# A change to a kernel

A Trainium2 kernel in Tile. Each change is traced through the code before it is run; then its result is given, and at the end why.

## The inputs

From the reference program:

~~~python
D_MODEL = 1024
BATCH = 1
SEQ = 512
DEPTH = 2
GRID_W = 64
CTX_LEN = 256
N_RET_HEADS = 4
RET_HEAD_DIM = 128
N_GLA_HEADS = 4
GLA_KEY_DIM = 64
GLA_VAL_DIM = 128
GLA_GATE_RANK = 16
GLA_GATE_NORM = 16.0
D_FF = 4 * D_MODEL
CHUNK = 64
ROPE_BASE = 10000.0
LN2 = 0.6931471805599453
EPS = 1e-6
RET_W = N_RET_HEADS * RET_HEAD_DIM
GLA_K = N_GLA_HEADS * GLA_KEY_DIM
GLA_V = N_GLA_HEADS * GLA_VAL_DIM
MIX_W = RET_W + GLA_V
IN_SPLITS = (RET_W, RET_W, RET_W, RET_W, GLA_K, GLA_K, GLA_V, GLA_V, GLA_GATE_RANK, GLA_GATE_RANK)
IN_W = 4 * RET_W + 2 * GLA_K + 2 * GLA_V + 2 * GLA_GATE_RANK
kernel_name = 'hybrid_retention_gla_dit_block'
_drawn_inputs = setup_inputs
def setup_inputs(seed: int = 0) -> dict:
    key = jax.random.key(seed)
    ks = jax.random.split(key, 17)
    f32 = jnp.float32
    def nrm(k, shape, s):
        return jax.random.normal(k, shape, f32) * s
    heads = jnp.arange(N_RET_HEADS, dtype=f32)
    base = jnp.stack([-(5.0 + heads) * LN2, -(5.5 + heads) * LN2], axis=0)
    ret_decay = base[None] + nrm(ks[8], (DEPTH, 2, N_RET_HEADS), 0.01)
    return {
        'x': nrm(ks[0], (BATCH, SEQ, D_MODEL), 1.0),
        'c': nrm(ks[1], (BATCH, D_MODEL), 1.0),
        'ctx': nrm(ks[2], (BATCH, CTX_LEN, D_MODEL), 1.0),
        'c_ctx': nrm(ks[3], (D_MODEL,), 1.0),
        'ada_w': nrm(ks[4], (DEPTH, D_MODEL, 6 * D_MODEL), 0.5 * D_MODEL ** -0.5),
        'ada_b': nrm(ks[5], (DEPTH, 6 * D_MODEL), 0.02),
        'norm1_g': 1.0 + nrm(ks[6], (DEPTH, D_MODEL), 0.02),
        'w_in': nrm(ks[7], (DEPTH, D_MODEL, IN_W), D_MODEL ** -0.5),
        'ret_decay': ret_decay,
        'gla_gate_up': nrm(ks[9], (DEPTH, 2, GLA_GATE_RANK, GLA_K), GLA_GATE_RANK ** -0.5),
        'gla_gate_b': nrm(ks[10], (DEPTH, 2, GLA_K), 0.1),
        'gla_norm_g': 1.0 + nrm(ks[11], (DEPTH, GLA_VAL_DIM), 0.02),
        'w_out': nrm(ks[12], (DEPTH, MIX_W, D_MODEL), MIX_W ** -0.5),
        'norm2_g': 1.0 + nrm(ks[13], (DEPTH, D_MODEL), 0.02),
        'w_mlp1': nrm(ks[14], (DEPTH, D_MODEL, D_FF), D_MODEL ** -0.5),
        'w_mlp2': nrm(ks[15], (DEPTH, D_FF, D_MODEL), D_FF ** -0.5),
        'final_g': 1.0 + nrm(ks[16], (D_MODEL,), 0.02),
    }
def setup_inputs(seed=0):
    import zlib
    import numpy as np
    out = dict(_drawn_inputs(seed))
    spreads = {}
    factors = {'norm1_g': 5.214,
     'gla_gate_b': 6.107,
     'gla_norm_g': 8.0,
     'norm2_g': 4.362,
     'final_g': 2.843}
    for name, (base, spread) in spreads.items():
        noise = np.random.default_rng([zlib.crc32(name.encode()), seed]).standard_normal(out[name].shape)
        drawn = base * np.exp(spread * noise) if base else spread * noise
        out[name] = jnp.asarray(drawn.astype(out[name].dtype))
    for name, factor in factors.items():
        out[name] = (out[name] * factor).astype(out[name].dtype)
    return out
~~~

## The kernel

This version passes the check below. Parts that the changes do not touch are left out, as marked.

~~~python
from contextlib import ExitStack
import numpy as np
import concourse.bass as bass
import concourse.tile as tile
from concourse import mybir
from concourse._compat import with_exitstack
F32 = mybir.dt.float32
F32R = mybir.dt.float32r
U8 = mybir.dt.uint8
AF = mybir.ActivationFunctionType
ALU = mybir.AluOpType
AX = mybir.AxisListType
P = 128
D = 1024
KK = D // P
LAT, CTX = 512, 256
T = LAT + CTX
NCH = T // P
DEPTH = 2
NH = 4
FF = 4096
EPS = 1e-6
GATE_NORM = 16.0
RET_SCALE = 128 ** -0.5
GLA_SCALE = 64 ** -0.5
UFF = 512
UT = UFF // P
NU = FF // UFF
WCOL = 1024
NSLOT = 36
NSPL = 6
NRAW = 4
AHEAD = 4
class Item:
    def __init__(self, name, fn, slabs=(), deps=(), ahead=AHEAD):
        self.name, self.fn, self.slabs, self.deps, self.ahead = name, fn, list(slabs), list(deps), ahead
class Chains:
    WIDTH = 3
    def __init__(self):
        self.live, self.queued, self.todo = [], [], []
    def start(self, gen):
        self.live.append(Chain(gen))
        self.live[-1].step()
        return self.live[-1]
    def queue(self, gen):
        self.todo.append(Chain(gen))
        return self.todo[-1]
    def tick(self):
        for c in self.live + self.queued:
            c.step()
        self.live = [c for c in self.live if not c.done]
        self.queued = [c for c in self.queued if not c.done]
        if self.todo and len(self.queued) < self.WIDTH:
            self.queued.append(self.todo.pop(0))
            self.queued[-1].step()
    def flush(self):
        while self.todo or self.queued:
            self.tick()
    def finish(self, chain):
        while not chain.done:
            self.tick()
# ... lines 62 to 70 left out
class Act:
    def __init__(self, hi, lo):
        self.hi, self.lo, self.made = hi, lo, []
# ... lines 74 to 77 left out
SCHEDULE = """
vg0 g0A g2A g1A
vg1 g0B g1B g2B
vg2 g1C g2C g0C
vr0 g0qk g1qk
vr1 g0S g0K g1S
vr2 g0D g1K tabs
gq1 g1D g0O g3A
gk1 g1O g0N g3B
g2qk qa0 g1N g3C
qb0 g2S g2K g3qk
ka0 g3S g3K g2D
kb0 g3D g2O
qa1 g3O g2N r11
qb1 r12 g3N
ka1 r13 r01
kb1 r1N r02
g5 r03 r31
g1 r32 r0N y5
g6 r33 y1 r21
g0 r22 y6 r3N
g3 r23 y0
# ... lines 100 to 105 stand in the diff
def build(ctx: ExitStack, tc, a):
    nc = tc.nc
    nc.scalar.preload_act_table_set("natural_log_exp_and_others")
    ctx.enter_context(tc.manual_schedule())
    const = ctx.enter_context(tc.tile_pool(name="const", bufs=1))
    wraw = ctx.enter_context(tc.tile_pool(name="wraw", bufs=NRAW))
    wspl = ctx.enter_context(tc.tile_pool(name="wspl", bufs=NSPL))
    tp = ctx.enter_context(tc.tile_pool(name="tab", bufs=1))
    mp = ctx.enter_context(tc.tile_pool(name="mp", bufs=NSLOT))
    tmp_pool = ctx.enter_context(tc.tile_pool(name="tmp", bufs=6))
    sp = ctx.enter_context(tc.tile_pool(name="small", bufs=2))
    dram = ctx.enter_context(tc.tile_pool(name="dram", bufs=1, space=bass.MemoryType.DRAM))
    ps = ctx.enter_context(tc.tile_pool(name="ps", bufs=7, space=bass.MemoryType.PSUM))
    psa = ctx.enter_context(tc.tile_pool(name="psa", bufs=1, space=bass.MemoryType.PSUM))
    ch = Chains()
    def bank(name):
        return ps.tile([P, 512], F32, tag="ps", name=name)
    def work(name, dt=F32):
        return mp.tile([P, T], dt, tag="m", name=name)
# ... lines 125 to 134 left out
    ALLG = [(0, LAT), (LAT, T)]
# ... lines 136 to 152 left out
    xs = [work(f"x_{kk}") for kk in range(KK)]
    def load_x(t0, t1):
        for kk in range(KK):
# ... lines 156 to 159 left out
    nc.vector.memset(ones_d, 1.0 / D)
# ... lines 161 to 177 left out
    class Slab:
        def __init__(self, src, name, engine=nc.vector):
            self.src, self.name, self.engine = src, name, engine
        def load(self):
            self.raw = wraw.tile([P, WCOL], F32, tag="raw", name=f"raw_{self.name}")
            nc.sync.dma_start(self.raw, self.src)
        def split(self):
            self.hi = wspl.tile([P, WCOL], F32R, tag="hi", name=f"hi_{self.name}")
            self.lo = wspl.tile([P, WCOL], F32R, tag="lo", name=f"lo_{self.name}")
            nc.scalar.copy(self.hi, self.raw)
            self.engine.tensor_sub(self.lo, self.raw, f32(self.hi))
    class RankSlab(Slab):
        def split(self):
            self.hi = wspl.tile([P, WCOL], F32R, tag="hi", name=f"hi_{self.name}")
            nc.scalar.copy(self.hi, self.raw)
            c = [t.rearrange("p (k m) -> p k m", m=P)[:, :, 32:64] for t in (self.hi, self.raw, f32(self.hi))]
            nc.vector.tensor_sub(*c)
    mod = [const.tile([P, 2, 48], F32, name=f"mod{l}") for l in range(DEPTH)]
    def ada_finish(l, pt, tiles, n, fold=1):
# ... lines 197 to 201 left out
        tt = bank(f"adat_{l}_{tiles[0]}")
# ... lines 203 to 205 left out
        src = tt.rearrange("p (j c m) -> p j c m", j=4, c=4)
        for i in range(fold * len(tiles)):
            f = tiles[i % len(tiles)]
            dst = mod[l][:, :, f : f + n // P]
            nc.vector.tensor_tensor(
                dst, src[:, 0 : n // P, i, 0:2].rearrange("p j v -> p v j"),
                dst if i >= len(tiles) else rep(adab[:, l, f : f + n // P], 2), op=ALU.add,
            )
    def ada_step(state, l, g, kk):
        if kk == 0:
            state["pt"] = psa.tile([P, 512], F32, tag="psa", name=f"ada_{l}_{g}")
        pt = state["pt"]
        w = state.pop("w", None)
        if w is None:
# ... lines 220 to 225 left out
        if kk == KK - 1:
            state["end", l, g] = ch.start(ada_finish(l, pt, [16 * g + 4 * c for c in range(4)], 512))
    def ada_load(l, g, kk):
        ws = []
        for i in range(2):
            w = wraw.tile([P, WCOL], F32, tag="raw", name=f"adaw_{l}_{g}_{kk}_{i}")
            c0 = g * 2048 + i * WCOL
            nc.sync.dma_start(w, a["ada_w"][l, kk * P : (kk + 1) * P, c0 : c0 + WCOL])
            ws.append(w)
        return ws
# ... lines 236 to 239 left out
    def ada_next():
        if ada_queue:
            l, g, kk = ada_queue.pop(0)
# ... lines 243 to 245 left out
    def ada_drain(l, g):
        while any(q[:2] == (l, g) for q in ada_queue):
            ada_next()
        ch.finish(ada_state["end", l, g])
# ... lines 250 to 253 left out
    def ada_sums(l):
        acc = tp.tile([P, 2, WCOL], F32, tag="rtab", name=f"adaacc_{l}")
        todo = [(u, kk) for u in range(6) for kk in range(KK)]
        def load(i):
            u, kk = todo[i]
            w = wraw.tile([P, WCOL], F32, tag="raw", name=f"adaw_{l}_{u}_{kk}")
            nc.sync.dma_start(w, a["ada_w"][l, kk * P : (kk + 1) * P, u * WCOL : (u + 1) * WCOL])
            return w
        nxt = load(0)
        for i, (u, kk) in enumerate(todo):
            w, nxt = nxt, load(i + 1) if i + 1 < len(todo) else None
            for v in range(2):
                c = cs[:, kk, v : v + 1]
                if kk == 0:
                    nc.vector.tensor_scalar(acc[:, v], w, c, None, op0=ALU.mult)
                else:
                    nc.vector.scalar_tensor_tensor(acc[:, v], w, c, acc[:, v], op0=ALU.mult, op1=ALU.add)
            yield
            if kk == KK - 1:
                pt = psa.tile([P, 512], F32, tag="psa", name=f"ada_{l}_{u}")
                for v in range(2):
                    for c in range(4):
                        nc.tensor.matmul(
                            pt[32 * c : 32 * c + 32, 0:256], onehot[:, v], acc[:, v, 256 * c : 256 * c + 256],
                            start=(v == 0), stop=(v == 1),
                        )
                ada_state["end", l] = ch.start(ada_finish(l, pt, [8 * u + 2 * c for c in range(4)], 256))
                yield
    QF = 256
    quarter_w = {}
    def quarter_load(q):
        for i in range(KK // 2):
            if q % 2 == 0:
                w = wspl.tile([P, 2, 2, QF], F32, tag="lo", name=f"adaw0_{q}_{i}")
                ws = [w[:, 0], w[:, 1]]
            else:
                ws = [
                    work(f"adaw0_{q}_{i}_{k}")[:, 0 : 2 * QF].rearrange("p (s f) -> p s f", s=2) for k in range(2)
                ]
            for k in range(2):
                kk = 2 * i + k
                src = a["ada_w"][0, kk * P : (kk + 1) * P, 0:2048].rearrange("p (s q f) -> p s q f", s=2, f=QF)
                nc.sync.dma_start(ws[k], src[:, :, q])
                quarter_w[q, kk] = ws[k]
    def quarter(q, middle=None, end=None):
        pt = psa.tile([P, 512], F32, tag="psa", name=f"ada0_{q}")
        for k2 in range(KK // 2):
            if k2 == 2 and middle:
                middle()
            for c in range(4):
                kk = 2 * k2 + c // 2
                nc.tensor.matmul(
                    pt[32 * c : 32 * c + 32, 0:QF], cs[:, kk, :], quarter_w[q, kk][:, c % 2],
                    start=(k2 == 0), stop=(k2 == KK // 2 - 1),
                )
# ... lines 309 to 317 stand in the diff
    quarter_load(2)
    quarter_load(3)
    def run(plan):
        order, last = [], {}
        for i, it in enumerate(plan):
            for s in it.slabs:
                if s not in last:
                    order.append(s)
                last[s] = i
        loaded = ready = 0
        def advance(i, upto):
            nonlocal loaded, ready
            upto = min(upto, len(order))
            while ready < upto:
                if ready >= NSPL and last[order[ready - NSPL]] >= i:
                    break
                while loaded < min(ready + NRAW - 2, len(order)):
                    order[loaded].load()
                    loaded += 1
                order[ready].split()
                ready += 1
        need = 0
        for i, it in enumerate(plan):
            for s in it.slabs:
                need = max(need, order.index(s) + 1)
            advance(i, need + it.ahead)
            assert ready >= need, it.name
            it.fn()
            ch.tick()
            if it.slabs:
                advance(i + 1, need + AHEAD)
# ... lines 349 to 361 stand in the diff
            xh, xl = acts[k].hi[:, t0:t1], acts[k].lo[:, t0:t1]
            w = slice(c0 + k * P, c0 + k * P + P)
            if isinstance(slab, RankSlab):
# ... lines 365 to 371 stand in the diff
            self.name, self.ssum, self.out, self.sums, self.late = name, None, [None] * KK, [], []
        def square(self, kk, t0, t1, first):
            if self.ssum is None:
                self.ssum = work(f"ssum_{self.name}")
            x, ssum = xs[kk][:, t0:t1], self.ssum[:, t0:t1]
            if first:
                nc.scalar.activation(ssum, x, AF.Square)
                return
            sq = temp(f"sq_{self.name}_{kk}_{t0}")[:, 0 : t1 - t0]
            nc.scalar.activation(sq, x, AF.Square)
            yield
            nc.vector.tensor_add(ssum, ssum, sq)
        def add_square(self, *args):
            self.sums.append(ch.start(self.square(*args)))
        def late_square(self, kk, t0, t1):
            sq = temp(f"sq_{self.name}_{kk}_{t0}")[:, 0 : t1 - t0]
            nc.scalar.activation(sq, xs[kk][:, t0:t1], AF.Square)
            self.late.append(sq)
        def stat(self, t0, t1):
            for c in self.sums:
                ch.finish(c)
            pt = bank(f"st_{self.name}_{t0}")
# ... lines 394 to 407 left out
        def apply(self, kk, l, shift, v, t0, t1):
            hh, hl = self.out[kk].hi[:, t0:t1], self.out[kk].lo[:, t0:t1]
# ... lines 410 to 417 left out
        def apply_all(self, l, shift, v, t0, t1, ks=range(KK)):
            for kk in ks:
                if self.out[kk] is None:
                    self.out[kk] = Act(
                        work(f"hh_{self.name}_{kk}", F32R), work(f"hl_{self.name}_{kk}", F32R)
                    )
            for kk in ks:
                c = ch.queue(self.apply(kk, l, shift, v, t0, t1))
                self.out[kk].made.append((t0, t1, c))
# ... lines 427 to 429 left out
            op0=ALU.mult, op1=ALU.add,
        )
    norm0 = Norm("n1_0")
    def squares(t0, t1, late=KK):
        for kk in range(KK):
            if kk < late:
                norm0.add_square(kk, t0, t1, kk == 0)
            else:
                norm0.late_square(kk, t0, t1)
            if kk:
                ch.tick()
    def fill(n):
        pt = bank(f"fill{n}")
        for _ in range(n):
            nc.tensor.matmul(pt[:, 0:P], ones_d, ones_d, start=True, stop=True)
    def quarter_norm(q, groups):
        for t0, t1 in groups:
            norm0.apply_all(0, 0, int(t0 > 0), t0, t1, (2 * q, 2 * q + 1))
# ... lines 448 to 461 stand in the diff
        quarter_end(0, end)
        fill(20)
        sl0[0].split()
# ... lines 465 to 472 stand in the diff
        end = quarter(1)
        quarter_norm(0, ALLG[1:])
        quarter_end(1, end)
        quarter_norm(1, ALLG)
        start_project(0, ALLG[1:])
        quarter_step(2)
        quarter_finish(2)
    def quarter_step(q):
        quarter_chain[q] = quarter(q)
        start_project(q - 1, ALLG)
    def quarter_finish(q):
        quarter_end(q, quarter_chain[q])
        quarter_norm(q, ALLG)
        for _ in range(6):
            ch.tick()
    late = {}
    def load_late():
        for name, shape in (("delta", [P, P]), ("ramp", [P, 2, P]), ("cosT", [P, LAT]), ("sinT", [P, LAT])):
            late[name] = load_const(name, shape)
    nrd = DEPTH * 2 * NH
    seg = const.tile([P, T], U8, name="seg")
    maskb = const.tile([P, NCH, P], U8, name="maskb")
    lgam = const.tile([P, nrd], F32, name="lgam")
    lgneg = const.tile([P, nrd], F32, name="lgneg")
    g128 = const.tile([P, nrd], F32, name="g128")
    kdec = const.tile([P, nrd], F32, name="kdec")
# ... lines 499 to 526 left out
    def layer(l, norm):
        both = l < DEPTH - 1
        GQ = ALLG if both else LATG
# ... lines 530 to 533 left out
        w_in = a["w_in"][l]
        pre = f"L{l}."
        tabs = {}
        def start():
            raw = temp(f"upraw_{l}")
            nc.sync.dma_start(raw, a["upw"][l])
            upw = tabs["upw"] = tp.tile([P, NH, P], F32R, tag="upw", name=f"upw_{l}")
# ... lines 541 to 543 left out
            tabs["ret"] = tp.tile([P, NH, 3, P], F32, tag="rtab", name=f"rtab_{l}")
        def tables(h):
            gf, gb = l * 2 * NH + h, l * 2 * NH + NH + h
            rtab = tabs["ret"]
# ... lines 548 to 554 left out
        sl = [(Slab if j else RankSlab)(w_in[j], f"wi{l}_{j}") for j in range(29)]
        def feat(j, name, groups, evac):
            def fn():
                for t0, t1 in groups:
                    pt = bank(f"ps_{name}_{t0}")
                    project(pt, sl[j], 0, act, t0, t1)
                    evac(pt[:, 0 : t1 - t0], t0, t1)
            return fn
        items = {}
        def block(name, fn, slabs):
            items[name] = Item(pre + name, fn, slabs)
        def stage(name, fn, *deps):
            items[name] = Item(pre + name, fn, (), deps)
        def d_evac(p_, t0, t1):
            if t0 == 0:
                tabs["d"] = work(f"dT_{l}", F32R)
            d = tabs["d"]
            nc.scalar.copy(d[:, t0:t1], p_)
            nc.vector.tensor_sub(d[64:96, t0:t1], p_[64:96], f32(d[64:96, t0:t1]))
        gq, gk = [None] * NH, [None] * NH
        def dup_evac(lst, hp2, nm, sc):
            def ev(p_, t0, t1):
                for i in range(2):
                    h = 2 * hp2 + i
                    if t0 == 0:
# ... lines 580 to 586 stand in the diff
            return ev
        def gq_evac(hp2):
            return dup_evac(gq, hp2, "gq", GLA_SCALE)
        def gk_evac(hp2):
            return dup_evac(gk, hp2, "gk", 1.0)
        def gqk_blocks(hp2):
            block(f"gq{hp2}", feat(1 + hp2, f"gq{l}_{hp2}", GQ, gq_evac(hp2)), [sl[1 + hp2]])
            block(f"gk{hp2}", feat(3 + hp2, f"gk{l}_{hp2}", ALLG, gk_evac(hp2)), [sl[3 + hp2]])
        def tok_blocks(nm, j0, vt, center):
            def mk(c2):
                def fn():
                    if c2 == 0:
                        vt[:] = [chunks(work(f"{nm}_{l}_{h}")) for h in range(NH)]
                    for c in (2 * c2, 2 * c2 + 1):
                        pt = bank(f"ps_{nm}{l}_{c}")
                        t0 = c * P
                        for kk in range(KK):
                            s = sl[j0 + kk // 2]
                            c0 = (kk % 2) * 512
                            act[kk].ready(ch, t0, t0 + P)
                            xh, xl = act[kk].hi, act[kk].lo
                            mm3(
                                pt, xh[:, t0 : t0 + P], xl[:, t0 : t0 + P], s.hi[:, c0 : c0 + 512],
                                s.lo[:, c0 : c0 + 512], kk == 0, kk == KK - 1,
# ... lines 611 to 625 left out
        on = [None] * 8
# ... lines 627 to 630 left out
        def head_norm(idx, gain, sq):
            for t0, t1 in GQ:
                pt = bank(f"hs_{l}_{idx}_{t0}")
# ... lines 634 to 637 left out
            if gain is None:
# ... lines 639 to 641 left out
        def gla(h):
# ... lines 643 to 645 left out
            hp2 = h // 2
            def gA():
                t, la = st["t"], st["la"] = work(f"gt_{nm}"), work(f"gl_{nm}")
                for t0, t1 in ALLG:
                    pt = bank(f"pgl_{nm}_{t0}")
                    p_ = pt[:, 0 : t1 - t0]
                    nc.tensor.matmul(p_, tabs["upw"][:, h], tabs["d"][:, t0:t1], start=True, stop=True)
# ... lines 653 to 678 left out
            def qk():
                q, k = gq[h], gk[h]
                nc.vector.tensor_mul(q[:, 0:NT], q[:, 0:NT], st["t"][:, 0:NT])
                nc.vector.tensor_mul(k, k, st["la"])
            def K():
                kt = st["kt"] = gk[h]
                pts = [bank(f"pkt_{nm}_{c0}") for c0, c1 in CG]
# ... lines 686 to 690 left out
            def S():
# ... lines 692 to 694 left out
                for c0, c1 in CQ:
                    pf, pb = bank(f"psf_{nm}_{c0}"), bank(f"psb_{nm}_{c0}")
                    pts.append((pf, pb))
                    for c in range(c0, c1):
                        t = slice(c * P, (c + 1) * P)
                        for r_, pp in ((slice(0, 64), pf), (slice(64, 128), pb)):
                            nc.tensor.matmul(pp[:, (c - c0) * P : (c - c0 + 1) * P], gk[h][r_, t], q[r_, t], start=True, stop=True)
# ... lines 702 to 707 left out
            def Dd():
# ... lines 709 to 711 left out
                pts = [bank(f"pds_{nm}_{c0}") for c0, c1 in CG]
# ... lines 713 to 736 left out
            def O():
                q = gq[h]
                pts = [bank(f"po_{nm}_{c0}") for c0, c1 in CQ]
# ... lines 740 to 751 left out
            stage(n_ + "qk", qk, n_ + "C", f"gq{hp2}", f"gk{hp2}")
            stage(n_ + "S", S, n_ + "qk")
            stage(n_ + "K", K, n_ + "qk")
            stage(n_ + "D", Dd, n_ + "K", n_ + "S", "vg2")
            stage(n_ + "O", O, n_ + "D")
            stage(n_ + "N", lambda: head_norm(4 + h, glag[:, l : l + 1], st["am"]), n_ + "O")
        rot = {}
        def rot_blocks(hp2):
            for nm, j in (("q", 13 + 4 * hp2), ("k", 15 + 4 * hp2)):
                groups = GQ if nm == "q" else ALLG
                def ev(part, nm=nm):
                    def fn(p_, t0, t1):
                        dst = rot.get((nm, hp2))
                        if dst is None:
                            dst = rot[(nm, hp2)] = [work(f"r{nm}_{l}_{hp2}_{i}") for i in range(2)]
# ... lines 767 to 778 left out
                        for i in range(2):
                            r_ = slice(64 * i, 64 * i + 64)
                            w = temp(f"rw_{l}_{hp2}_{nm}{i}")
# ... lines 782 to 785 left out
                block(f"{nm}a{hp2}", feat(j, f"{nm}a{l}_{hp2}", groups, ev(0)), [sl[j]])
                block(f"{nm}b{hp2}", feat(j + 1, f"{nm}b{l}_{hp2}", groups, ev(1)), [sl[j + 1]])
        def ret(h):
            st = {}
            nm = f"{l}_{h}"
            hp2, i = h // 2, h % 2
            gf, gb = l * 2 * NH + h, l * 2 * NH + NH + h
            def R1():
                q, k = rot[("q", hp2)][i], rot[("k", hp2)][i]
                pr = st["pr"] = work(f"pr_{nm}")
                sc = [bank(f"prs_{nm}_{c0}") for c0, c1 in CQ]
# ... lines 797 to 800 left out
                tr = [bank(f"prk_{nm}_{c0}") for c0, c1 in CG]
# ... lines 802 to 804 left out
                for (c0, c1), pt in zip(CQ, sc):
                    nc.vector.scalar_tensor_tensor(
                        chunks(pr)[:, c0:c1], chunks(pt[:, 0 : (c1 - c0) * P]), RET_SCALE, rep(tabs["ret"][:, h, 0], c1 - c0),
                        op0=ALU.mult, op1=ALU.mult,
                    )
                kt = st["kt"] = [k, work(f"rkb_{nm}")]
# ... lines 811 to 814 left out
                qd = st["qd"] = [q, work(f"rqb_{nm}")]
                for d in (1, 0):
                    nc.gpsimd.tensor_tensor(
                        chunks(qd[d])[:, 0:nq], chunks(q)[:, 0:nq], rep(tabs["ret"][:, h, 1 + d], nq), op=ALU.mult
                    )
            def R2():
                st["s"] = [chunks(t) for t in st["kt"]]
                pts = {}
                for d in range(2):
                    for c0, c1 in reversed(CG):
                        pt = bank(f"prd_{nm}_{d}_{c0}")
# ... lines 826 to 844 left out
            def R3():
                pts = [bank(f"pro_{nm}_{c0}") for c0, c1 in CQ]
# ... lines 847 to 857 left out
            stage(n_ + "1", R1, f"qb{hp2}", f"kb{hp2}", "tabs")
            stage(n_ + "2", R2, n_ + "1", "vr2")
# ... lines 860 to 863 left out
        def gate_block(idx):
            def ev(p_, t0, t1):
                if t0 == 0:
                    sg[idx] = work(f"sg_{l}_{idx}")
# ... lines 868 to 876 left out
        def y_chain(idx, y):
            o = on[idx][:, 0:NT]
            nc.vector.tensor_mul(o, o, sg[idx][:, 0:NT])
            nc.scalar.copy(y.hi[:, 0:NT], o)
            yield
            nc.vector.tensor_sub(y.lo[:, 0:NT], o, f32(y.hi[:, 0:NT]))
        def y_stage(idx):
            def fn():
                y = ya[idx] = Act(work(f"yh_{l}_{idx}", F32R), work(f"yl_{l}_{idx}", F32R))
                y.made.append((0, NT, ch.start(y_chain(idx, y))))
            head = f"r{idx}N" if idx < 4 else f"g{idx - 4}N"
            stage(f"y{idx}", fn, head, f"g{idx}")
        tok_blocks("vg", 5, vg, False)
        tok_blocks("vr", 9, vr, True)
        gqk_blocks(1)
        for i in range(2):
            rot_blocks(i)
        for idx in range(KK):
            gate_block(idx)
        stage("tabs", lambda: [tables(h) for h in range(NH)])
        for h in range(NH):
            gla(h)
        for h in range(NH):
            ret(h)
        for idx in range(KK):
# ... lines 902 to 907 stand in the diff
                for j, _, groups, ev in firsts:
                    for t0, t1 in groups:
                        ev(acc0[j, t0][:, 0 : t1 - t0], t0, t1)
            plan = [
                Item(pre + "norm", start_norms, ahead=0),
                Item(pre + "q3", lambda: quarter_step(3), ahead=0),
                Item(pre + "q3n", lambda: quarter_finish(3), ahead=0),
                Item(pre + "q3p", lambda: start_project(3, ALLG), ahead=0),
                Item(pre + "head", head, ahead=4),
            ]
        else:
            done = []
            def together(i):
                todo = [(j, bank(f"ps_{nm}_1_{groups[i][0]}"), *groups[i], ev)
                        for j, nm, groups, ev in firsts if i < len(groups)]
                for kk in range(KK):
                    for j, pt, t0, t1, _ in todo:
                        project(pt, sl[j], 0, act, t0, t1, [kk], 0, KK - 1)
                    if kk == 5 and i == 0:
                        next_norm(norm, l, 1)
                done.extend(todo)
            def evacuate():
                while done:
                    _, pt, t0, t1, ev = done.pop(0)
                    ev(pt[:, 0 : t1 - t0], t0, t1)
            plan = [
                Item(pre + "start", start, ahead=0),
                Item(pre + "firsts0", lambda: together(0), [sl[j] for j in (0, 1, 3)], ahead=0),
# ... lines 936 to 943 stand in the diff
                assert seen.issuperset(it.deps), (nm, it.deps)
                plan.append(it)
                if nm == "vg0" and l == 0:
                    plan.append(Item("setup", setup))
                if it.slabs and l == 0:
                    plan.append(Item("ada", ada_first if nm == "vg0" else ada_next))
            seen.update(row)
        assert not items
        wo = [Slab(a["w_out"][l, j], f"wo{l}_{j}") for j in range(KK)]
        wo2 = {j: Slab(a["w_out"][l, j], f"wob{l}_{j}") for j in range(KK - NSPL)}
        if l:
            wo2[0].engine = nc.gpsimd
        TG = [(0, 0, LAT), (1, LAT, T)] if both else [(0, 0, 256), (0, 256, 512)]
        norm2 = Norm(f"n2_{l}")
        second = list(range(KK - NSPL, KK)) + list(range(KK - NSPL))
        korder = [5, 1, 6, 0, 3, 7, 2, 4]
        held = {}
        def wo_part(j, ks, g, slab):
            v, t0, t1 = TG[g]
            def fn():
                if ks[0] == korder[0]:
                    held[j, g] = bank(f"pwo_{l}_{j}_{g}")
                pt = held[j, g]
                project(pt, slab, 0, ya, t0, t1, ks, korder[0], korder[-1])
                if ks[-1] == korder[-1]:
                    residual(j, pt, l, 16, v, t0, t1)
                    norm2.add_square(j, t0, t1, j == (second[0] if g else 0))
            return fn
        def reload():
            for kk in range(KK):
                xs[kk] = work(f"x{l}_{kk}")
                nc.gpsimd.dma_start(xs[kk][:, 0:NT], spill[kk] if l else a["xT"][kk])
        def n2_stat(g):
            def fn():
# ... lines 978 to 983 left out
                norm2.apply_all(l, 24, *TG[g])
                if g:
                    ch.flush()
            return fn
        if l == 0:
            plan.append(Item("ada1", lambda: ada_drain(0, 1)))
        plan.append(Item("reload", reload))
        NE = 4
        for j in range(NE):
            plan.append(Item(f"wo{j}", wo_part(j, korder[:6], 0, wo[j]), [wo[j]]))
        for j in range(NE):
            plan.append(Item(f"wo{j}", wo_part(j, korder[6:], 0, wo[j]), [wo[j]]))
        for j in range(NE, KK):
            plan.append(Item(f"wo{j}", wo_part(j, korder, 0, wo[j]), [wo[j]]))
        for i, j in enumerate(second):
            s = wo[j] if j >= KK - NSPL else wo2[j]
            plan.append(Item(f"wo{j}b", wo_part(j, korder, 1, s), [s]))
            if i == 0:
                plan.append(Item("n2stat0", n2_stat(0)))
        m1 = [Slab(a["w_mlp1"][l, j], f"m1_{l}_{j}") for j in range(FF // P)]
        if l:
            for j in (1, 3):
                m1[j].engine = nc.gpsimd
        m2 = [[Slab(a["w_mlp2"][l, u, jp], f"m2_{l}_{u}_{jp}") for jp in range(KK // 2)] for u in range(NU)]
        hid = {}
        nxt = Norm(f"n1_{l + 1}")
        def m1_chain(a_, pt, name, t0, t1):
            r = temp(f"relu_{name}")[:, 0 : t1 - t0]
            nc.scalar.activation(r, pt[:, 0 : t1 - t0], AF.Relu)
            nc.scalar.activation(a_.hi[:, t0:t1], r, AF.Square)
            nc.gpsimd.tensor_mul(r, r, r)
            yield
            nc.vector.tensor_sub(a_.lo[:, t0:t1], r, f32(a_.hi[:, t0:t1]))
        def m1_part(u, m, groups):
            j = u * UT + m
            def fn():
                if (u, m) not in hid:
                    hid[u, m] = Act(work(f"hidh_{l}_{j}", F32R), work(f"hidl_{l}_{j}", F32R))
                for t0, t1 in groups:
                    pt = bank(f"pm1_{l}_{j}_{t0}")
                    project(pt, m1[j], 0, norm2.out, t0, t1)
                    c = ch.start(m1_chain(hid[u, m], pt, f"{l}_{j}_{t0}", t0, t1))
                    hid[u, m].made.append((t0, t1, c))
            return fn
        def m2_part(u, jps, groups, last):
            def fn():
                hs = [hid[u, m] for m in range(UT)]
                todo = []
                for jp in jps:
                    for jj in range(2):
                        for v, t0, t1 in groups:
                            todo.append((2 * jp + jj, m2[u][jp], jj * 512, v, t0, t1))
                for i in range(0, len(todo), 4):
                    pts = [bank(f"pm2_{l}_{u}_{j}_{t0}") for j, s, c0, v, t0, t1 in todo[i : i + 4]]
                    for ks in (range(0, UT - 1), range(UT - 1, UT)):
                        for pt, (j, s, c0, v, t0, t1) in zip(pts, todo[i : i + 4]):
                            project(pt, s, c0, hs, t0, t1, ks)
                    for pt, (j, s, c0, v, t0, t1) in zip(pts, todo[i : i + 4]):
                        residual(j, pt, l, 40, v, t0, t1)
                        if last and not both and t0 and j >= KK - 2:
                            nxt.late_square(j, t0, t1)
                        elif last:
# ... lines 1046 to 1049 left out
        whole = ALLG if both else LATG
        vwhole = [(v, t0, t1) for v, (t0, t1) in enumerate(whole)]
        g0, g1 = [TG[0][1:]], [TG[1][1:]]
# ... lines 1053 to 1057 left out
        def m1_item(u, m, groups=whole):
            plan.append(Item(f"m1.{u}.{m}", m1_part(u, m, groups), [m1[u * UT + m]]))
            if u:
                plan.append(Item("ada", mlp_ada))
        def m2_item(u, jps, groups=vwhole, last=False):
            plan.append(Item(f"m2.{u}.{jps}", m2_part(u, jps, groups, last), [m2[u][jp] for jp in jps]))
            if not last:
                plan.append(Item("ada", mlp_ada))
        early = [(0, m) for m in range(UT)] + [(1, 0)] * l
        for i, (u, m) in enumerate(early):
            m1_item(u, m, g0)
            if i == 1 + l:
                plan.append(Item("n2stat1", n2_stat(1)))
        for u, m in early:
            m1_item(u, m, g1)
# ... lines 1073 to 1082 left out
        for g in range(2):
            for jps in ([0], [1], [2], [3]) if both or g else ([0, 1], [2], [3]):
                m2_item(NU - 1, jps, TG[g : g + 1], True)
                if g == 1 and jps == [0]:
                    plan.append(Item("nx0", lambda: next_norm(nxt, l + 1, 0)))
        return plan, nxt
    def next_norm(nxt, l, g):
        if l < DEPTH:
            if g == 0:
                for _ in ada_state["sums"]:
                    pass
                ch.finish(ada_state["end", l])
                nxt.scales(l, 8, n1g)
            nxt.stat(*ALLG[g])
            nxt.apply_all(l, 0, g, *ALLG[g])
            if g:
                ch.flush()
            return
        t0, t1 = 256 * g, 256 * g + 256
        pooled = (0, 1) if g else ()
        for kk in pooled:
# ... lines 1104 to 1119 left out
        for c in [ch.queue(out(kk)) for kk in order]:
            if g:
                ch.finish(c)
    plan, norm = [], norm0
    for l in range(DEPTH):
        items, norm = layer(l, norm)
        plan += items
    plan.append(Item("end", lambda: next_norm(norm, DEPTH, 1)))
# ... lines 1128 to 1134 left out
    ang = np.concatenate([ang, ang], 0).astype(np.float32)
    p = np.arange(P, dtype=np.float32)
    sgn = np.ones((P, 2), np.float32) / np.float32(GATE_NORM)
    sgn[64:, 0] *= -1
    sgn[:64, 1] *= -1
    ramp = np.stack([p + 1, P - p])
    return {
        "cosT": np.cos(ang), "sinT": np.sin(ang), "ident": np.eye(P, dtype=np.float32),
        "delta": p[None] - p[:, None], "ramp": np.broadcast_to(ramp[None], (P, 2, P)),
        "pcol": np.stack([P - 1 - p, p], 1), "sgn": sgn,
    }
def _slabs(w, cols):
    k, n = w.shape
    return w.reshape(k // P, P, n // cols, cols).transpose(2, 1, 0, 3)
def _layout(inputs):
    g = {k: np.asarray(v) for k, v in inputs.items()}
    f = {}
    xT = np.concatenate([g["x"][0], g["ctx"][0]], 0).T
    f["xT"] = xT.reshape(KK, P, T)
    f["cvec"] = np.stack([g["c"][0].reshape(KK, P).T, g["c_ctx"].reshape(KK, P).T], 1)
    f["ada_w"] = g["ada_w"]
    f["adab"] = g["ada_b"].reshape(DEPTH, 48, P).transpose(2, 0, 1)
    f["n1g"] = g["norm1_g"].reshape(DEPTH, KK, P).transpose(2, 0, 1)
    f["n2g"] = g["norm2_g"].reshape(DEPTH, KK, P).transpose(2, 0, 1)
    f["fing"] = g["final_g"].reshape(KK, P).T
    f["glag"] = g["gla_norm_g"].T
    gb = g["gla_gate_b"].reshape(DEPTH, 2, NH, 64)
    f["gateb"] = gb.transpose(1, 3, 0, 2).reshape(P, DEPTH, NH)
    f["rdec"] = np.broadcast_to(g["ret_decay"].reshape(1, -1), (P, DEPTH * 2 * NH))
    up = np.zeros((DEPTH, 32, NH, P), np.float32)
    gu = g["gla_gate_up"].reshape(DEPTH, 2, 16, NH, 64)
    for d in range(2):
        up[:, 16 * d : 16 * d + 16, :, 64 * d : 64 * d + 64] = gu[:, d]
    f["upw"] = np.concatenate([up] * 4, 1).reshape(DEPTH, P, NH * P)
    w = g["w_in"]
    q0, k0, v0, g0, gq0, gk0, gv0, gg0, d0 = 0, 512, 1024, 1536, 2048, 2304, 2560, 3072, 3584
    tiles = []
    for l in range(DEPTH):
        wl = w[l]
        dpad = np.concatenate([wl[:, d0 : d0 + 32]] * 4, 1)
        cols = [dpad] + [wl[:, o + 128 * i : o + 128 * i + 128] for o in (gq0, gk0) for i in range(2)]
        ts = [_slabs(c, P)[0].reshape(P, WCOL) for c in cols]
        def moving(o):
            s = _slabs(wl[:, o : o + 512], 512)[0]
            return [s[:, 2 * q : 2 * q + 2].reshape(P, WCOL) for q in range(4)]
        ts += moving(gv0) + moving(v0)
        i1 = np.concatenate([np.arange(32), 64 + np.arange(32)])
        for pr in range(2):
            for o in (q0, k0):
                for part in (i1, i1 + 32):
                    idx = np.concatenate([o + (2 * pr + h) * 128 + part for h in range(2)])
                    ts.append(_slabs(wl[:, idx], P)[0].reshape(P, WCOL))
        for o in (g0, gg0):
            ts += [_slabs(wl[:, o + 128 * i : o + 128 * i + 128], P)[0].reshape(P, WCOL) for i in range(4)]
        tiles.append(np.stack(ts))
    f["w_in"] = np.stack(tiles)
    f["w_out"] = np.stack([_slabs(g["w_out"][l], P).reshape(KK, P, WCOL) for l in range(DEPTH)])
    f["w_mlp1"] = np.stack([_slabs(g["w_mlp1"][l], P).reshape(FF // P, P, WCOL) for l in range(DEPTH)])
    m2 = g["w_mlp2"].reshape(DEPTH, NU, UFF // P, P, KK // 2, 2, P)
    f["w_mlp2"] = m2.transpose(0, 1, 4, 3, 5, 2, 6).reshape(DEPTH, NU, KK // 2, P, WCOL)
    f.update(_constants())
    return {k: np.ascontiguousarray(v) for k, v in f.items()}
def kernel(**inputs):
    import concourse.bacc as _bacc
    from concourse.bass_utils import run_bass_kernel_spmd as _run
    arrays = _layout(inputs)
    nc = _bacc.Bacc("TRN2", target_bir_lowering=False, num_devices=1)
    a = {
        k: nc.dram_tensor(f"in_{k}", v.shape, mybir.dt.from_np(v.dtype), kind="ExternalInput").ap()
        for k, v in arrays.items()
    }
    a["out"] = nc.dram_tensor("out", (KK, P, LAT), F32, kind="ExternalOutput").ap()
    with tile.TileContext(nc) as tc:
        build(tc, a)
    r = _run(nc, [{f"in_{k}": v for k, v in arrays.items()}], core_ids=[0])
    o = r.results[0]["out"]
    return np.ascontiguousarray(o.reshape(D, LAT).T).reshape(1, LAT, D)
~~~

## The check

Each version is built for the chip and then run in the instruction-level simulator with its race detector on. The run must end, and the outputs must be finite and agree with the reference within bounds. A version can fail by a data race, a semaphore race, a deadlock, NaN or inf, wrong values, a read of memory that it has not written, or a refusal by the build. The simulator fills memory that was never written with NaN and refuses most reads of bytes that still belong to an earlier tile. Tile gives a tile its slot at its first write; tiles of one tag take their slots in the order in which the code first writes them, while other ready work may be reordered; a deadlock over slots is found when the kernel is built. The race detector takes semaphore waits and drains, with what follows from them, as order. Queue order serves between TensorE's matmuls and transposes, except in the row-tile case below; on another engine it does not order a compute instruction's write after an earlier compute instruction's read, whatever the distance. It also counts as data races, when nothing orders them, two engines on one PSUM bank and 32-partition quadrant, reads included; two matmuls from different row tiles of one tiling mode into one bank and quadrant; and two Pool instructions in which different Q7 cores both read or both write the same 16 partitions, the cores being counted from each operand's start partition. A wait on an engine's compute instruction covers its earlier compute instructions. Most reads of SBUF or PSUM bytes last written under another tensor's name are refused, padding included.

## Change 1, to the kernel above

~~~diff
--- before.py
+++ after.py
@@ -100,6 +100,32 @@
 g7 y3 r2N
 g2 y7
 g4 y2
+y4
+"""
+SCHEDULE0 = """
+vg0 g0A g2A g1A
+vg1 g0B g1B g2B
+vg2 g1C g2C g0C
+vr0 g0qk g1qk
+vr1 g0S g0K g1S
+vr2 g0D g1K tabs
+gq1 g1D g0O g3A
+qa0 g1O g0N g3B
+g2qk qb0 g1N g3C
+ka0 g2S g2K g3qk
+kb0 g3S g3K g2D
+qa1 g3D g2O
+qb1 g3O g2N r11
+ka1 r12 g3N
+kb1 r13 r01
+g5 r1N r02
+g1 r03 r31
+g6 r32 r0N y5
+g0 r33 y1 r21
+g3 r22 y6 r3N
+g7 r23 y0
+g2 y3 r2N
+g4 y7 y2
 y4
 """
 @with_exitstack
@@ -309,9 +335,9 @@
         if end:
             end()
         return ch.start(ada_finish(0, pt, [2 * q, KK + 2 * q], QF, 2))
-    sl0 = {j: (RankSlab if j == 0 else Slab)(a["w_in"][0, j], f"wi0_{j}") for j in (0, 1, 3)}
+    sl0 = {j: (RankSlab if j == 0 else Slab)(a["w_in"][0, j], f"wi0_{j}") for j in (0, 1, 3, 4)}
     quarter_load(0)
-    for j in (0, 1, 3):
+    for j in (0, 1, 3, 4):
         sl0[j].load()
     load_x(LAT, T)
     quarter_load(1)
@@ -349,13 +375,14 @@
     def split(src, hi, lo):
         nc.scalar.copy(hi, src)
         nc.vector.tensor_sub(lo, src, f32(hi))
-    def mm3(out, wh, wl, xh, xl, first, last):
-        nc.tensor.matmul(out, wh, xh, start=first, stop=False)
-        nc.tensor.matmul(out, wh, xl, start=False, stop=False)
-        nc.tensor.matmul(out, wl, xh, start=False, stop=last)
+    def mm3(out, wh, wl, xh, xl, first, last, **kw):
+        nc.tensor.matmul(out, wh, xh, start=first, stop=False, **kw)
+        nc.tensor.matmul(out, wh, xl, start=False, stop=False, **kw)
+        nc.tensor.matmul(out, wl, xh, start=False, stop=last, **kw)
     def project(pt, slab, c0, acts, t0, t1, ks=None, first=0, last=None):
         ks = range(len(acts)) if ks is None else ks
         last = len(acts) - 1 if last is None else last
+        kw = {"skip_group_check": True} if first is None else {}
         out = pt[:, 0 : t1 - t0]
         for k in ks:
             acts[k].ready(ch, t0, t1)
@@ -365,7 +392,7 @@
                 nc.tensor.matmul(out, slab.hi[:, w], xh, start=k == first, stop=False)
                 nc.tensor.matmul(out, slab.hi[:, w], xl, start=False, stop=k == last)
             else:
-                mm3(out, slab.hi[:, w], slab.lo[:, w], xh, xl, k == first, k == last)
+                mm3(out, slab.hi[:, w], slab.lo[:, w], xh, xl, k == first, k == last, **kw)
         ch.tick()
     class Norm:
         def __init__(self, name):
@@ -448,14 +475,20 @@
     def quarter_end(q, chain):
         ch.finish(chain)
         norm0.scales(0, 8, n1g, 2 * q, 2 * q + 2)
-    START = (0, 1, 3)
+    START = (0, 1, 3, 4)
     acc0, quarter_chain = {}, {}
     def start_project(q, groups):
         for j in START:
             for t0, t1 in groups:
-                if q == 0:
-                    acc0[j, t0] = bank(f"ps0_{j}_{t0}")
-                project(acc0[j, t0], sl0[j], 0, norm0.out, t0, t1, (2 * q, 2 * q + 1), 0, KK - 1)
+                shared = t0 and j in START[1::2]
+                if q == 0 and shared:
+                    acc0[j, t0] = acc0[START[START.index(j) - 1], "bank"][:, t1 - t0 : 2 * (t1 - t0)]
+                elif q == 0:
+                    pt = bank(f"ps0_{j}_{t0}")
+                    acc0[j, t0] = pt[:, 0 : t1 - t0]
+                    if t0:
+                        acc0[j, "bank"] = pt
+                project(acc0[j, t0], sl0[j], 0, norm0.out, t0, t1, (2 * q, 2 * q + 1), None if shared else 0, KK - 1)
     def start_norms():
         squares(0, LAT)
         end = quarter(0, lambda: norm0.stat(0, LAT))
@@ -465,8 +498,8 @@
         quarter_norm(0, ALLG[:1])
         for _ in range(4):
             ch.tick()
-        sl0[1].split()
-        sl0[3].split()
+        for j in START[1:]:
+            sl0[j].split()
         squares(LAT, T, 5)
         start_project(0, ALLG[:1])
         norm0.stat(LAT, T)
@@ -580,7 +613,7 @@
                         lst[h] = work(f"{nm}_{l}_{h}")
                     for d in range(2):
                         dst, src = lst[h][64 * d : 64 * d + 64, t0:t1], p_[64 * i : 64 * i + 64]
-                        if i and l == 0 and hp2 == 0:
+                        if i and l == 0 and (hp2 == 0 or lst is gk):
                             nc.vector.tensor_scalar(dst, src, sc, None, op0=ALU.mult)
                         else:
                             nc.scalar.mul(dst, src, sc)
@@ -902,6 +935,8 @@
             y_stage(idx)
         firsts = ((0, "d", ALLG, d_evac), (1, "gq0", GQ, gq_evac(0)), (3, "gk0", ALLG, gk_evac(0)))
         if l == 0:
+            firsts += ((4, "gk1", ALLG, gk_evac(1)),)
+        if l == 0:
             def head():
                 start()
                 load_late()
@@ -936,8 +971,10 @@
                 Item(pre + "firsts1", lambda: together(1), [sl[j] for j in (0, 3)]),
                 Item(pre + "firsts", evacuate),
             ]
-        seen = {"d", "gq0", "gk0"}
-        for line in SCHEDULE.split("\n")[1:-1]:
+        seen = {"d", "gq0", "gk0"} | ({"gk1"} if l == 0 else set())
+        if l == 0:
+            items.pop("gk1")
+        for line in (SCHEDULE if l else SCHEDULE0).split("\n")[1:-1]:
             row = line.split()
             for nm in row:
                 it = items.pop(nm)
~~~

### Trace

1. The diff, hunk by hunk.
   - SCHEDULE0 is added for layer 0: the SCHEDULE rows with `gk1` removed and later items shifted. It affects issue order and tag "m" lifetimes.
   - `sl0` gains slab 4: one more "raw" tile and one more DMA on the sync queue.
   - `mm3` and `project` gain `**kw` and a `first=None` mode that never sets start.
   - `START` becomes (0, 1, 3, 4). `acc0` may put two slabs' context columns into one PSUM bank.
   - `start_norms` splits slabs 1, 3 and 4: one more "hi" tile and one more "lo" tile.
   - `dup_evac` moves one gk1 half to VectorE in layer 0.
   - `firsts` gains `gk1`; `items.pop("gk1")` and the SCHEDULE/SCHEDULE0 choice follow.

2. Do the schedule and item bookkeeping hold? `items.pop("gk1")` happens before the rows run, and SCHEDULE0 has no `gk1`, so it is not popped twice. `seen` contains "gk1", so `g2qk` has its dependency, and `gq1` sits two rows before `g2qk`. SCHEDULE0 puts each of qa0, qb0, ka0, kb0 before `r11`. `g2A` to `g2C` come early, as before. The asserts have no printed cause to fire.

3. Raw slots: NRAW is 4 and slabs 0, 1, 3, 4 load first, taking all four. The "norm" item has `ahead=0` and no slabs, so `advance(0, 0)` loads nothing before the splits. A later raw tile waits on those splits. The raw pool by itself is full but not overcommitted here.

4. PSUM: `START[1::2]` is (1, 4). For t0=512, slab 0 takes a bank with columns 0:256 and slab 1 takes `[:, 256:512]`; slabs 3 and 4 do the same. Banks held are 4 for t0=0 plus 2 for t0=512, six in all, as the former 3 × 2; `ps` has 7, leaving one for `stat`. The widths fit one 2 KiB bank.

5. Does the shared half accumulate onto stale data? At q=0 the loop runs j=0 before j=1, and slab 0's k=0 matmul has start=True. The Trainium skill's page on PSUM says such a matmul clears the written bits over the whole bank in the quadrants that it writes, and later matmuls without the flag overwrite where the bit is clear. Slab 1's k=0 matmul therefore overwrites columns 256:512 and later ones add. Slab 0's later matmuls have start=False, since k==0 occurs once. The sharing is sound, for slabs 3 and 4 as well.

6. VectorE evacuation for gk1: `lst is gk` selects `tensor_scalar` from PSUM to an F32 SBUF tile, the form already used for hp2=0. It has one PSUM input and one SBUF output. The operands are legal, and `acc0[j, t0][:, 0 : t1 - t0]` slices the AP within its width.

7. Now the split pool. "hi": NSPL=6 slots, with slabs 0, 1, 3, 4 taking 4. That fits.

8. "lo": which tiles share this tag? `Slab.split` makes one per slab; `RankSlab.split` makes none. But `quarter_load` also does `w = wspl.tile([P, 2, 2, QF], F32, tag="lo", ...)` when `q % 2 == 0`, for i in range(4). Each is 2·2·256·4 = 4096 bytes, the same as a slab's lo. So `quarter_load(0)` takes 4 and `quarter_load(2)`, printed before `run`, takes 4 more; quarters 1 and 3 use `work` tiles.

9. First-write order in the tag: q0 tiles 0..3 (slots 1–4), q2 tiles 0 and 1 (slots 5–6), q2 tiles 2 and 3 (waiting for two q0 tiles), then slab 1 lo, slab 3 lo, slab 4 lo. q0 tiles are released by `quarter(0)`, which is issued at the top of `start_norms` and does not need the slabs. Four slots free: q2 tiles 2 and 3 take two, and slabs 1 and 3 take two. Occupancy is 4 + 2 = 6, exactly NSPL, which is where the unchanged kernel stood. Slab 4 lo is the seventh.

10. Can any of the six be released before slab 4 lo is needed? Slab 1 and 3 lo are read by `start_project` through q=3, so they last the longest. The q2 tiles are read only by `quarter(2)`, called from `quarter_step(2)` as `quarter_chain[q] = quarter(q)`. In `start_norms` that call comes after `start_project(0, ALLG[:1])` and `start_project(0, ALLG[1:])`. With START now containing 4, `start_project(0, ALLG[:1])` issues `mm3(out, slab.hi[:, w], slab.lo[:, w], ...)` for slab 4, whose third matmul reads slab 4 lo.

11. The cycle: slab 4's `tensor_sub` into lo waits for a q2 tile's release; that release waits for the `quarter(2)` matmuls; those stand on the TensorE queue behind slab 4's matmul; that matmul waits for the `tensor_sub`. The Trainium skill's page on TensorE says MATMULs start and complete in program order, so the later matmuls cannot overtake in hardware.

12. Could build-time reordering hoist `quarter(2)`? The build runs under `tc.manual_schedule()`, which keeps the written order. Moreover `quarter(2)` needs the one `psa` bank, freed after quarter 1's `ada_finish`. That chain's VectorE `tensor_tensor` comes after slab 4's `tensor_sub` on VectorE, which the skill describes as strict FIFO. A second path into the same cycle closes the escape.

13. Weighing: the PSUM sharing, the raw tiles and the schedule rows hold. The lo tag needs seven live tiles in six slots, and the only early releases stand behind the consumer of the seventh. This does not depend on timing. The earlier tag "m" lifetime of gk1 cannot be summed in full from the printed lines, and it comes later. The forecast is a slot deadlock found when the kernel is built.

Verdict before the run: it deadlocks (chance of passing: 4 in 100).

### Result

The version deadlocked.

~~~text
DeadlockException: Deadlock detected!
Tile lo_wi0_4_334 (needed by I-336, InstTensorTensor from kernel.py::214) is waiting for a slot of tag 'lo' of pool 'wspl' (bufs=6); all of that tag's slots are held by adaw0_2_0_199, adaw0_2_1_202, adaw0_2_2_205, adaw0_2_3_208, lo_wi0_1_326, lo_wi0_3_330.
Tile sq_n1_0_7_512_354 (needed by I-355, InstActivation from kernel.py::415) is waiting for a slot of tag 't' of pool 'tmp' (bufs=6); all of that tag's slots are held by sq_n1_0_1_512_338, sq_n1_0_2_512_341, sq_n1_0_3_512_344, sq_n1_0_4_512_347, sq_n1_0_5_512_350, sq_n1_0_6_512_352.
Tile raw_wi0_8_711 (needed by I-712, InstDMACopy from kernel.py::209) is waiting for a slot of tag 'raw' of pool 'wraw' (bufs=4); all of that tag's slots are held by raw_wi0_4_173, raw_wi0_5_697, raw_wi0_6_699, raw_wi0_7_705.
If the tiles on a line above must be live at the same time, raise bufs= for their tag or give some of them another tag.
  line 1244, in kernel: with tile.TileContext(nc) as tc:
~~~

## Trying a fix

Steps 8 to 11 found it: `lo_wi0_4_334` waits at I-336 while `adaw0_2_0` to `adaw0_2_3`, `lo_wi0_1` and `lo_wi0_3` hold all 6 slots. The repair must supply one early `lo` slot; `hi` has two spare, so two quarter-2 tiles move there without more SBUF.

~~~diff
--- before.py
+++ after.py
@@ -311,5 +311,5 @@
         for i in range(KK // 2):
             if q % 2 == 0:
-                w = wspl.tile([P, 2, 2, QF], F32, tag="lo", name=f"adaw0_{q}_{i}")
+                w = wspl.tile([P, 2, 2, QF], F32, tag="hi" if q and i > 1 else "lo", name=f"adaw0_{q}_{i}")
                 ws = [w[:, 0], w[:, 1]]
             else:
~~~

After quarter 0 releases its four tiles, `lo` holds two quarter-2 tiles plus slabs 1, 3 and 4: five of 6. `hi` holds two quarter-2 tiles plus four slabs: exactly 6, and the next splits come at "head", after `quarter(2)` and the last `start_project`. Both tags keep 4096-byte tiles, so SBUF is unchanged. The `tmp` and `raw` waits hang on the same stalled subtraction. The remaining risk is tag "m", where both gk1 tiles now live earlier, before `vr0`; 36 slots may be tight. Chance of passing: 77 in 100.

The patched version deadlocked.

~~~text
DeadlockException: Deadlock detected!
Tile vr_0_3_1123 (needed by I-1155, InstTensorScalarPtr from kernel.py::651) is waiting for a slot of tag 'm' of pool 'mp' (bufs=36); all of that tag's slots are held by dT_0_737, gk_0_0_752, gk_0_1_755, gk_0_2_762, gk_0_3_765, gl_0_0_880, gl_0_1_904, gl_0_2_892, gq_0_0_742, gq_0_1_745, gt_0_0_879, gt_0_1_903, gt_0_2_891, hh_n1_0_0_313, hh_n1_0_1_315, hh_n1_0_2_424, hh_n1_0_3_426, hh_n1_0_4_541, hh_n1_0_5_543, hh_n1_0_6_633, hh_n1_0_7_635, hl_n1_0_0_314, hl_n1_0_1_316, hl_n1_0_2_425, hl_n1_0_3_427, hl_n1_0_4_542, hl_n1_0_5_544, hl_n1_0_6_634, hl_n1_0_7_636, vg_0_0_784, vg_0_1_785, vg_0_2_786,  [cut]
Tile raw_wi0_16_1392 (needed by I-1393, InstDMACopy from kernel.py::209) is waiting for a slot of tag 'raw' of pool 'wraw' (bufs=4); all of that tag's slots are held by adaw_0_1_4_0_1268, adaw_0_1_4_1_1270, raw_wi0_14_1114, raw_wi0_15_1386.
[cut]
~~~

### A second try, on top of the first

The first patch worked but hid another fault: no `lo` wait is printed. Now `vr_0_3_1123` lacks an `m` slot at I-1155. The list is cut after 32 holders: 16 `hh`/`hl`, `dT`, two `gq`, four `gk`, six `gt`/`gl`, three `vg`; the rest are likely `vg_0_3` and `vr_0_0` to `vr_0_2`. `vr_0_3` is the 37th for 36 slots; `g0qk`, which last reads a `gt` and a `gl` in the printed code, stands behind `vr0`. Change 1 set it off by evacuating `gk1` in `firsts`. The repair must offset those two tiles until the old `gk1` place; merely moving `g0qk` may leave `gq1` short. Head 2's gates therefore move later, and the SCHEDULE0 hoists that enlarge the same set return to SCHEDULE's places; early `gk1` stays.

~~~diff
--- before.py
+++ after.py
@@ -104,27 +104,31 @@
 """
 SCHEDULE0 = """
-vg0 g0A g2A g1A
-vg1 g0B g1B g2B
-vg2 g1C g2C g0C
+vg0 g0A g1A
+vg1 g0B g1B
+vg2 g1C g0C
 vr0 g0qk g1qk
 vr1 g0S g0K g1S
 vr2 g0D g1K tabs
-gq1 g1D g0O g3A
-qa0 g1O g0N g3B
-g2qk qb0 g1N g3C
-ka0 g2S g2K g3qk
-kb0 g3S g3K g2D
-qa1 g3D g2O
-qb1 g3O g2N r11
-ka1 r12 g3N
-kb1 r13 r01
-g5 r1N r02
-g1 r03 r31
-g6 r32 r0N y5
-g0 r33 y1 r21
-g3 r22 y6 r3N
-g7 r23 y0
-g2 y3 r2N
-g4 y7 y2
+gq1 g1D g0O g2A
+g1O g0N g2B
+g2C
+g2qk g3A qa0 g1N
+g3B
+qb0 g2S g2K g3C
+g3qk
+ka0 g3S g3K g2D
+kb0 g3D g2O
+qa1 g3O g2N r11
+qb1 r12 g3N
+ka1 r13 r01
+kb1 r1N r02
+g5 r03 r31
+g1 r32 r0N y5
+g6 r33 y1 r21
+g0 r22 y6 r3N
+g3 r23 y0
+g7 y3 r2N
+g2 y7
+g4 y2
 y4
 """
~~~

At `vr0` the count becomes 35, as in the unchanged kernel: two more `gk`, one `gt` and one `gl` fewer. `g2A` takes the place where `g3A` stood, and `g3A` follows `g2qk`, so the printed counts should not exceed the old peaks; `dT` lives longer, and the tail equals SCHEDULE. Every printed dependency stands in an earlier row. The risk is a left-out dependency or tile of the gate stages, or a further hidden fault. Chance of passing: 77 in 100.

The patched version passed the check.

The runs confirm both slot faults: the first patch ended the `lo` wait, and with the new rows the build finishes and the check passes, not run on a chip. The two patches together cure both. The second try says that the first patch "hid another fault"; it was the first fault that hid the second, and the first patch uncovered it. That the repair "must offset those two tiles" is too strict at `vr0`: there one tile fewer already fits 36 slots, and whether a later place needs both rests on left-out lines. It gives up SCHEDULE0's hoisted blocks and leaves gate stages in rows without a projection. That "merely moving `g0qk` may leave `gq1` short" rests on left-out lines; no run tested that smaller move, nor each moved row alone.

## Why change 1 failed

A slot comes free only when the last use of its tile, read or write, has finished, and on an in-order queue, where no other slot of the tag is free or can come free, that use must not stand behind work that needs the new tile. Before the change `lo` fitted exactly: the four quarter 2 tiles and slabs 1 and 3 made six, and `quarter(2)` could run without a seventh.

The second fault falls under the same rule in tag "m", where a waiting evacuation of `vr` holds back the stages that would free gate tiles. The line of I-1155 is left out, so that it shares a queue with the multiplications of `g0qk` is inferred. What protected it was the order of the old rows: `gk1` was evacuated only after `g0qk` and `g1qk`, so the peak at `vr0` stayed at 35 of 36. Making `gk1` early adds two tiles where one slot was spare, so at least one tile must start later, be freed earlier or be given another slot; the patched rows delay head 2's gates, two tiles at `vr0`. The first cure moves two tiles to a tag with free slots, the second changes which tiles are live together, and both leave the check as it was.

On a chip. The build stops while the instructions are being ordered, so no program exists and nothing reaches a chip.

The trace in hindsight. The forecast of a deadlock was right, and for the first fault by the real cause: steps 8 to 11 decided it. It missed the second fault, which the first hid. The dependencies of step 2 hold, but step 13's "the schedule rows hold" is false for tag "m". Step 13 named the tag "m" lifetime of `gk1` as open and left it; adding the tiles live at `vr0` from the printed `work` calls already gives 37 for 36 slots.

Step 12 rests partly on unseen ground: that `tc.manual_schedule()` "keeps the written order", and that the `psa` bank is "freed after quarter 1's `ada_finish`", whose reads of `pt` stand in left-out lines. The printed `tensor_tensor` there reads `tt`, not `pt`, so the second path is not shown. The result settles that no reordering broke the cycle, not why. The PSUM sharing of step 5 was reached only by the patched version, which keeps it and passes.

To carry over. When a change makes one more tile of a shared tag live early, count every user of that tag, preloads under other names included, and check whether the instructions that free a slot stand behind the new tile's writer or reader on an in-order queue. Do this for every tag that the change touches: the first deadlock can hide the next.
